# A change to a kernel

A Trainium2 kernel in raw Bass. Each change is traced through the code before it is run; then its result is given, and at the end why.

## The inputs

From the reference program:

~~~python
D_MODEL = 1024
BATCH = 1
SEQ = 256
DEPTH = 2
GRID_W = 64
CTX_LEN = 256
N_EVEN = (DEPTH + 1) // 2
N_ODD = DEPTH // 2
EPS = 1e-6
CONV_CH = D_MODEL // 2
CONV_W = 3
NA_HEADS = 8
NA_HEAD_DIM = D_MODEL // 2 // NA_HEADS
NA_DIM = NA_HEADS * NA_HEAD_DIM
WIN_H = 8
WIN_W = 16
EVEN_IN = 3 * CONV_CH + 3 * NA_DIM
EVEN_OUT = CONV_CH + NA_DIM
RET_HEADS = 4
RET_QK_DIM = D_MODEL // RET_HEADS
RET_V_DIM = 2 * RET_QK_DIM
RET_CHUNK = 128
RET_QK = RET_HEADS * RET_QK_DIM
RET_V = RET_HEADS * RET_V_DIM
ODD_IN = 2 * RET_QK + 2 * RET_V
ROPE_BASE = 10000.0
N_GROUPS = 4
EXPERTS_PER_GROUP = 8
EXPERT_HIDDEN = D_MODEL // 4
TOP_K_IN_GROUP = 2
GROUP_HIDDEN = EXPERTS_PER_GROUP * EXPERT_HIDDEN
kernel_name = 'hybrid_dit_shortconv_natten_retnet_hmoe'
_drawn_inputs = setup_inputs
def setup_inputs(seed: int = 0) -> dict:
    key = jax.random.key(seed)
    ks = jax.random.split(key, 24)
    f32 = jnp.float32
    D = D_MODEL
    def nrm(k, shape, s):
        return jax.random.normal(k, shape, f32) * s
    decay_base = -(5.0 + jnp.arange(RET_HEADS, dtype=f32)) * math.log(2.0)
    return {
        'x': nrm(ks[0], (BATCH, SEQ, D), 1.0),
        'c': nrm(ks[1], (BATCH, D), 1.0),
        'ctx': nrm(ks[2], (BATCH, CTX_LEN, D), 1.0),
        'c_ctx': nrm(ks[3], (D,), 1.0),
        'ada_w': nrm(ks[4], (DEPTH, D, 6 * D), 0.5 * D ** -0.5),
        'ada_b': nrm(ks[5], (DEPTH, 6 * D), 0.02),
        'norm1_g': 1.0 + nrm(ks[6], (DEPTH, D), 0.02),
        'norm2_g': 1.0 + nrm(ks[7], (DEPTH, D), 0.02),
        'w_in_e': nrm(ks[8], (N_EVEN, D, EVEN_IN), D ** -0.5),
        'conv_w': nrm(ks[9], (N_EVEN, CONV_W, CONV_CH), CONV_W ** -0.5),
        'na_rpb': nrm(ks[10], (N_EVEN, NA_HEADS, 2 * WIN_H - 1, 2 * WIN_W - 1), 0.1),
        'w_out_e': nrm(ks[11], (N_EVEN, EVEN_OUT, D), EVEN_OUT ** -0.5),
        'w_in_o': nrm(ks[12], (N_ODD, D, ODD_IN), D ** -0.5),
        'ret_decay_f': decay_base + nrm(ks[13], (N_ODD, RET_HEADS), 0.05),
        'ret_decay_b': decay_base + nrm(ks[14], (N_ODD, RET_HEADS), 0.05),
        'w_out_o': nrm(ks[15], (N_ODD, RET_V, D), RET_V ** -0.5),
        'router_gw': nrm(ks[16], (DEPTH, D, N_GROUPS), D ** -0.5),
        'router_gb': nrm(ks[17], (DEPTH, N_GROUPS), 0.01),
        'router_ew': nrm(ks[18], (DEPTH, D, N_GROUPS * EXPERTS_PER_GROUP), D ** -0.5),
        'router_eb': nrm(ks[19], (DEPTH, N_GROUPS * EXPERTS_PER_GROUP), 0.01),
        'moe_w1': nrm(ks[20], (DEPTH, N_GROUPS, D, GROUP_HIDDEN), D ** -0.5),
        'moe_w3': nrm(ks[21], (DEPTH, N_GROUPS, D, GROUP_HIDDEN), D ** -0.5),
        'moe_w2': nrm(ks[22], (DEPTH, N_GROUPS, GROUP_HIDDEN, D), EXPERT_HIDDEN ** -0.5),
        'final_g': 1.0 + nrm(ks[23], (D,), 0.02),
    }
def setup_inputs(seed=0):
    import zlib
    import numpy as np
    out = dict(_drawn_inputs(seed))
    spreads = {}
    factors = {'norm1_g': 3.565,
     'norm2_g': 3.814,
     'na_rpb': 36.029,
     'router_gb': 27.945,
     'router_eb': 18.453,
     'final_g': 8.645}
    for name, (base, spread) in spreads.items():
        noise = np.random.default_rng([zlib.crc32(name.encode()), seed]).standard_normal(out[name].shape)
        drawn = base * np.exp(spread * noise) if base else spread * noise
        out[name] = jnp.asarray(drawn.astype(out[name].dtype))
    for name, factor in factors.items():
        out[name] = (out[name] * factor).astype(out[name].dtype)
    return out
~~~

## The kernel

This version passes the check below. Parts that the changes do not touch are left out, as marked.

~~~python
from contextlib import ExitStack
import numpy as np
import concourse.bass as bass
from concourse import mybir
F32 = mybir.dt.float32
F32R = mybir.dt.float32r
U32 = mybir.dt.uint32
I32 = mybir.dt.int32
ALU = mybir.AluOpType
ACT = mybir.ActivationFunctionType
AX_X = mybir.AxisListType.X
P = 128
D = 1024
# ... lines 14 to 21 left out
R_HEADS = 4
# ... lines 23 to 37 left out
BANKS = 8
# ... lines 39 to 49 left out
def shape_constants():
# ... lines 51 to 71 left out
    parts = [dist, np.maximum(dist, 0), np.maximum(-dist, 0)]
# ... lines 73 to 85 left out
def plan_jobs():
    jobs = {}
    n = 0
    def add(*name):
        nonlocal n
        jobs[name] = n
        n += 1
# ... lines 93 to 99 left out
        for half in range(2):
# ... lines 101 to 139 left out
        n += EXPERTS * PER_EXPERT
    experts(0)
    for t in range(2):
# ... lines 143 to 157 stand in the diff
        if h + 1 < R_HEADS:
            add("rq", h + 1)
        for t in range(2):
            add("ro", h, t)
        if h + 1 < R_HEADS:
            for t in range(2):
                add("rg", h + 1, t)
# ... lines 165 to 179 left out
def split_unit(j):
    return U_GROUPS_E[j // 2] + j % 2 if j < 12 else U_WIN_O + 4 * ((j - 12) // 2) + j % 2
# ... lines 182 to 188 left out
A_HIGH = 12288
# ... lines 190 to 194 left out
A_HOT, A_VALUED = 9216, 10240
A_RQ, A_RK, A_RV, A_RG, A_RY, A_RD = 0, 512, 1536, 3584, 4608, 8704
# ... lines 197 to 202 stand in the diff
     decay_f, decay_b, w_out_o, router_gw, router_gb, router_ew, router_eb, moe_w1, moe_w3, moe_w2,
     final_g) = ins
    shape_c, ret_c = consts
    stack = ExitStack()
    with stack:
        def sb(name, shape, dt=F32):
            return stack.enter_context(nc.sbuf_tensor(name, shape, dt))
        def sem(name):
            return stack.enter_context(nc.semaphore(name))
        mod_rows_d = nc.dram_tensor("mod_rows_d", [12, 2, D], F32).ap()
        h2_d = [nc.dram_tensor(f"h2_d{l}", [TILES[l] * P, D], F32).ap() for l in range(2)]
        table_d = [nc.dram_tensor(f"table_d{l}", [TILES[l] * P * EXPERTS, 1], U32).ap() for l in range(2)]
        y_d = [nc.dram_tensor(f"y_d{l}", [TILES[l] * P * 4, D // 2], F32).ap() for l in range(2)]
        def both_types(name, shape):
            with nc.sbuf_tensor(name + "_parts", shape, F32R) as parts:
                pass
            return sb(name, shape), parts
        ring, ring_parts = both_types("ring", [P, RING, UNIT])
        arena, arena_parts = both_types("arena", [P, ARENA])
        res = sb("res", [P, 4, D])
        hT, hT_parts = both_types("hT", [P, KC, 4 * P])
        bc_gate, gate_parts = both_types("bc_gate", [P, 2, D])
        con = sb("con", [P, CONST_N])
        gate_parts = gate_parts[:, :, :].rearrange("p s (a n) -> p (s a) n", n=512)
        crow = bc_gate[0:16, 0, 0:P]
        csil = bc_gate[0:16, 0, P:2 * P]
        cwrow = bc_gate[0:12, 0, 2 * P:3 * P]
# ... lines 230 to 253 left out
        def A(at, *shape):
            n = 1
            for s in shape:
                n *= s
            v = arena[:, at:at + n]
            if len(shape) == 2:
                v = v.rearrange("p (a b) -> p a b", b=shape[1])
            if len(shape) == 3:
                v = v.rearrange("p (a b c) -> p a b c", b=shape[1], c=shape[2])
            return v
# ... lines 264 to 266 left out
        free_s = [sem(f"psum_free{b}") for b in range(BANKS)]
# ... lines 268 to 272 left out
        s_zero = sem("zeroed")
        s_stored = [sem(f"mod_rows_stored{i}") for i in range(2)]
# ... lines 275 to 281 stand in the diff
        s_mixed = sem("mixer_added")
        s_h2, s_h2_out = sem("h2_ready"), sem("h2_stored")
        s_rw = sem("router_in")
        s_gap, s_rexp = sem("router_gap_ready"), sem("router_exp_ready")
        s_members, s_addr = sem("members_ready"), sem("addresses_ready")
# ... lines 287 to 293 left out
        s_y_in, s_comb = [sem(f"expert_rows_in{t}") for t in range(4)], sem("tile_combined")
# ... lines 295 to 303 left out
        s_dve, s_pool = sem("vector_step"), sem("gpsimd_step")
# ... lines 305 to 308 left out
        def bank(n):
            return banks[n % BANKS]
        def job(*name):
            return JOBS[name]
        def begin(eng, n, turn=0):
            if isinstance(turn, int):
                v = n // BANKS + 2 * turn
                if v > 0:
                    eng.wait_ge(free_s[n % BANKS], v)
            else:
                eng.wait_ge(free_s[n % BANKS], turn * 2 + n // BANKS)
        def done(eng, n, turn=0):
            eng.wait_ge(full_s[n % BANKS], turn * 2 + (n // BANKS + 1))
        def taken(eng, n, turn=0):
            eng.wait_ge(free_s[n % BANKS], turn * 2 + (n // BANKS + 1))
        def arrived(eng, n, turn=0):
            eng.wait_ge(arrived_s[n % RING], turn * 16 + 16 * (n // RING + 1))
        def unit(n):
            return ring[:, n % RING, :]
        def parts(n):
            return ring_parts[:, n % RING, :]
# ... lines 330 to 337 left out
        stored_value = []
# ... lines 339 to 375 left out
        def high_rows(layer, k):
            if k < 4:
                return gate_parts[:, k:k + 2, :]
            at = A_HIGH + 512 * (k - 4) if layer == 0 else A_HIGH_ODD[k // 2 - 2]
# ... lines 380 to 386 left out
        def _(sp):
# ... lines 388 to 499 left out
            for t in range(2):
                sp.wait_ge(s_fin, t + 1)
                sp.dma_start(out[0, t * P:(t + 1) * P, :], A(A_Y[t] + D, D)).then_inc(s_out, 16)
            sp.wait_ge(s_out, 32)
        @block.gpsimd
        def _(pool):
            steps = [0]
            def step(ins):
                steps[0] += 1
                ins.then_inc(s_pool, 1)
                pool.wait_ge(s_pool, steps[0])
            for i, d in enumerate((decay_f, decay_b)):
                pool.dma_start(dec[:, 4 * i:4 * i + 4], bass.AP(d.tensor, 0, [[0, P], [1, R_HEADS]])
# ... lines 513 to 516 left out
            def load_ada_rows(a):
                layer, q = ada_name(a)
                for s in range(2):
                    pool.dma_start(ada_rows[s:P:32, a % 2, 0, :],
                                   ada_b[layer, q * D:(q + 1) * D].rearrange("(j n) -> j n", n=256)
# ... lines 522 to 526 left out
            def store_mod_rows(a):
                taken(pool, job("ada", *ada_name(a)))
                if a % 6 >= 2:
                    for s in range(2):
                        pool.dma_start(mod_rows_d[a, s].rearrange("(j n) -> j n", n=256),
                                       mod_rows[s:P:32, a % 2, :]).then_inc(s_stored[a % 2], 16)
            def broadcast(to, a, landed):
                pool.wait_ge(s_stored[a % 2], stored_value[a])
                src = bass.AP(mod_rows_d.tensor, a * 2 * D, [[0, P], [1, 2 * D]])
                pool.dma_start(to, src).then_inc(landed, 16)
            load_ada_rows(0)
            load_ada_rows(1)
            def low_rows(layer, t):
                cols = slice(t * P, (t + 1) * P)
                pool.wait_ge(s_high_rows, 4 * layer + t + 1)
                for k in (0, 2):
# ... lines 543 to 548 stand in the diff
            for t in range(4):
                low_rows(0, t)
            for a in range(2, 4):
                store_mod_rows(a)
                load_ada_rows(a + 2)
            for r in range(ROWS):
                for i in range(ROWS):
                    src = bass.AP(rpb_rev.tensor, (i - r + 7) * 31 - 48, [[1, GRID_W], [15 * 31, HEADS], [1, GRID_W]])
# ... lines 557 to 561 left out
            gate_rows = bc_gate[:, :, :].rearrange("p s d -> p (s d)")
            done(pool, job("v", 3))
            broadcast(gate_rows, 2, s_gate)
            def router_weights(layer):
# ... lines 566 to 569 left out
                pool.dma_start(rb[:, 0:GROUPS], bass.AP(router_gb.tensor, layer * GROUPS, [[0, P], [1, GROUPS]])
                               ).then_inc(s_rw, 16)
                pool.dma_start(rb[:, GROUPS:36], bass.AP(router_eb.tensor, layer * EXPERTS, [[0, P], [1, EXPERTS]])
# ... lines 573 to 579 left out
            def scale_and_shift(layer):
                if layer == 0:
                    taken(pool, job("s", 4 * HEADS - 1))
                else:
                    done(pool, job("ryT", R_HEADS - 1, 1))
                broadcast(A(A_BCA, 2 * D), 6 * layer + 4, s_ab)
# ... lines 586 to 592 stand in the diff
                n0 = job("moe", layer)
                rows_out = nt * P * 4
                done(pool, job("rT", layer, nt - 1, 1))
                pool.wait_ge(s_h2_out, 64 if layer == 0 else 96)
                pool.wait_ge(s_idx, layer + 1)
                def gather(expert, u, copies):
                    pool.tensor_copy(gnow[0:S, u:u + 1], gidx[0:S, bass.ds(expert, 1)]).then_inc(s_now, 1)
                    pool.wait_ge(s_now, copies)
                    pool.sem_inc(s_pool_seen, 1)
                    pool.indirect_dma_start(
                        A(A_XG + u * D, D)[0:S, :], None, h2_d[layer],
                        bass.IndirectOffsetOnAxis(gnow[0:S, u:u + 1], 0),
                        bounds_check=nt * P - 1, oob_is_err=False).then_inc(s_gath[u], 16)
                def scatter(expert, u, turn, copies):
                    taken(pool, n0 + PER_EXPERT * u + 3, turn)
                    pool.tensor_copy(snow[0:2 * S, u:u + 1], sidx[0:2 * S, bass.ds(expert, 1)]).then_inc(s_now, 1)
                    pool.wait_ge(s_now, copies)
                    pool.sem_inc(s_pool_seen, 1)
                    pool.indirect_dma_start(
                        y_d[layer], bass.IndirectOffsetOnAxis(snow[0:2 * S, u:u + 1], 0),
# ... lines 613 to 630 left out
            def overflow(layer):
# ... lines 632 to 636 left out
                with pool.If(count > S):
                    pool.wait_ge(s_addr, layer + 1)
# ... lines 639 to 646 left out
                    with pool.Fori(0, passes) as b:
                        with pool.Fori(0, EXPERTS) as e:
                            n = b * EXPERTS + e
                            for half in range(2):
                                pool.dma_start(
                                    ov_table[half * S:(half + 1) * S, :],
                                    table_d[layer].rearrange("(r e) a -> r (e a)", e=EXPERTS)[
                                        bass.ds(b * S + S, S), bass.ds(e, 1)],
# ... lines 655 to 657 left out
                            pool.indirect_dma_start(A(A_XG, D)[0:S, :], None, h2_d[layer],
                                                    bass.IndirectOffsetOnAxis(ov_idx[0:S, 0:1], 0),
# ... lines 660 to 663 left out
                            pool.indirect_dma_start(y_d[layer], bass.IndirectOffsetOnAxis(ov_idx[0:2 * S, 1:2], 0),
# ... lines 665 to 672 left out
            scale_and_shift(0)
            store_mod_rows(10)
# ... lines 675 to 685 stand in the diff
            scale_and_shift(1)
            experts(1)
            overflow(1)
            pool.dma_start(A(A_SQUARES, D), bass.AP(final_g.tensor, 0, [[0, P], [1, D]])).then_inc(s_fin_g, 16)
        @block.scalar
        def _(act):
# ... lines 692 to 699 left out
            def mean_squares(tiles, squares, wait=None):
                for t in tiles:
                    if wait:
                        wait(t)
                    act.activation(squares or A(A_Y[t], D), res[:, t, :], ACT.Square, accum_out=stat[:, 0, t:t + 1]).then_inc(s_ms, 1)
# ... lines 705 to 714 left out
            def high_weights(*js):
                for j in js:
                    n = split_unit(j)
                    arrived(act, n)
                    room(act, n + 2)
                    act.activation(parts(n + 2), unit(n), ACT.Copy).then_inc(arrived_s[(n + 2) % RING], 16)
            def turn_rows(layer, tiles):
                for t in tiles:
# ... lines 723 to 727 left out
                        ins = act.activation(hT[:, k, t * P:(t + 1) * P], bank(n)[:, k * P:(k + 1) * P], ACT.Identity,
                                             bias=modT[:, layer, 0, k, s:s + 1], scale=modT[:, layer, 1, k, s:s + 1])
# ... lines 730 to 736 stand in the diff
            turn_rows(0, range(4))
            high_weights(1, 2)
            for ch in range(4):
# ... lines 740 to 743 left out
                act.activation(A(A_CONV, 512), bank(n)[:, :], ACT.Copy).then_inc(free_s[n % BANKS], 1)
                high_weights(*((3,), (4, 5), (6, 7), (8, 9))[ch])
            for ch in range(4):
                n = job("q", ch)
                done(act, n)
                act.activation(A(A_Q, 4, 512)[:, ch, :], bank(n)[:, :], ACT.Copy).then_inc(free_s[n % BANKS], 1)
            high_weights(10, 11)
            for ch in range(4):
                n = job("k", ch)
                done(act, n)
                act.activation(A(A_K, 4, 512)[:, ch, :], bank(n)[:, :], ACT.Copy).then_inc(free_s[n % BANKS], 1)
            for t in range(4):
                n = job("v", t)
                done(act, n)
                act.activation(A(A_V, 4, 512)[:, t, :], bank(n)[:, :], ACT.Copy).then_inc(free_s[n % BANKS], 1)
            def turned(i):
                n = job("pt", i)
                h, qt = divmod(i, 4)
                keys = 4 if qt < 2 else 2
                done(act, n)
                act.activation(A(A_PT + (i // 2 % 2) * 1024, 4, SEQ)[:, 0:keys, (qt % 2) * P:(qt % 2 + 1) * P],
                               bank(n)[:, 0:keys * P].rearrange("p (k q) -> p k q", q=P), ACT.Copy
                               ).then_inc(free_s[n % BANKS], 1)
# ... lines 767 to 774 left out
            def expert_rows_turned(layer):
                nt = TILES[layer]
                base = 0 if layer == 0 else 4
                for tiles in NORM2_GROUPS[layer]:
                    mean_squares(tiles, A(A_SQUARES, D), wait=lambda t: act.wait_ge(s_mixed, base + t + 1))
                    roots(tiles[0], tiles[-1] + 1)
                for t in range(nt):
                    n = job("rT", layer, t, 0)
                    done(act, n)
                    act.activation(hT[:, 0:4, t * P:(t + 1) * P],
                                   bank(n)[:, :].rearrange("p (k q) -> p k q", q=P), ACT.Copy
                                   ).then_inc(free_s[n % BANKS], 1)
# ... lines 787 to 791 left out
            def experts(layer):
                S = SLOTS[layer]
                n0 = job("moe", layer)
                with act.Fori(0, TURNS) as it:
                    for u in range(EPI):
# ... lines 797 to 799 left out
                        act.activation(A(A_XGT + b * 512, KC * S), bank(n)[:, 0:KC * S], ACT.Copy).then_inc(free_s[n % BANKS], 1)
# ... lines 801 to 804 left out
                        act.activation(A(A_HIDT + b * 128, 2 * S), bank(n + 2)[:, 0:2 * S], ACT.Copy
                                       ).then_inc(free_s[(n + 2) % BANKS], 1)
            def overflow(layer):
# ... lines 808 to 811 left out
                with act.If(count > S):
                    for u in range(EPI):
                        act.wait_ge(s_scat[u], 16 * (TURNS * (layer + 1) + 1))
                    with act.Fori(0, (TILES[layer] * P // S - 1) * EXPERTS) as n:
                        act.wait_ge(o("p1"), n + 1)
                        act.activation(A(A_XGT, KC * S), banks[0][:, 0:KC * S], ACT.Copy).then_inc(o("a1"), 1)
# ... lines 818 to 821 left out
                        act.activation(A(A_HIDT, 2 * S), banks[2][:, 0:2 * S], ACT.Copy).then_inc(o("a3"), 1)
                        act.wait_ge(o("y"), n + 2)
                        act.activation(A(A_YS, 512)[0:2 * S, :], banks[3][0:2 * S, :], ACT.Copy).then_inc(o("a4"), 1)
# ... lines 825 to 827 left out
            def weigh_first(layer, t):
                act.wait_ge(s_y_in[t], 16 * (layer + 1))
                y = A(A_Y[t], D)
                act.activation(y, y, ACT.Copy, scale=gates[:, 0, t:t + 1]).then_inc(s_first, 1)
            def combined(base):
                return lambda t: act.wait_ge(s_comb, base + t + 1)
            high_weights(12, 13)
            for t in range(3):
                weigh_first(0, t)
            mean_squares(range(2), None, combined(0))
# ... lines 838 to 854 stand in the diff
                ins.then_inc(s_rexps, 1)
            tab = lambda k: A(A_RTAB + 512 * k, 512)
            for h in range(R_HEADS):
                for ch in range(2):
                    n = job("rk", h, ch)
                    done(act, n)
                    act.activation(A(A_RK, 2, 512)[:, ch, SEQ:512], bank(n)[:, SEQ:512], ACT.Copy).then_inc(s_ctx_keys, 1)
# ... lines 862 to 871 left out
                                    bias=dec[:, 32 + h:33 + h]))
                mark(act.activation(A(A_EXP, 512), tab(0), ACT.Exp, scale=dec[:, h:h + 1],
# ... lines 874 to 883 stand in the diff
                    done(act, n)
                    if t:
# ... lines 886 to 889 left out
                if h + 1 < R_HEADS:
                    high_weights(22 + 6 * h, 23 + 6 * h)
                    silu_gate(h + 1)
                for t in range(2):
                    n = job("ryT", h, t)
                    done(act, n)
                    act.activation(A(A_RY, 16, SEQ)[:, 4 * h:4 * h + 4, t * P:(t + 1) * P],
                                   bank(n)[:, :].rearrange("p (k q) -> p k q", q=P), ACT.Copy
                                   ).then_inc(free_s[n % BANKS], 1)
# ... lines 899 to 907 left out
        def _(pe):
# ... lines 909 to 936 left out
            def mod_turn(layer, q):
                a = 6 * layer + q
                n = job("modT", layer, q)
                begin(pe, n)
# ... lines 941 to 948 left out
            def turn_rows(layer, tiles):
                for t in tiles:
                    pe.wait_ge(s_xn, 4 * layer + t + 1)
                    for half in range(2):
                        n = job("hT", layer, t, half)
                        begin(pe, n)
                        xn = A(norm_place(layer, t), D)
                        for k in range(4):
                            turn(n, bank(n)[:, k * P:(k + 1) * P], xn[:, (4 * half + k) * P:(4 * half + k + 1) * P], P, k == 3)
            def rows_ready(layer, tiles):
                pe.wait_ge(s_rows, 4 * layer + tiles[-1] + 1)
                pe.wait_ge(s_low_rows, 4 * layer + tiles[-1] + 1)
# ... lines 961 to 964 left out
            def w_parts(j, k, c0, w):
                n = split_unit(j)
                return tuple(parts(i)[:, 256 * k + c0:256 * k + c0 + w] for i in (n + 2, n))
# ... lines 968 to 974 stand in the diff
            def by_rows(n, layer, j, t):
                product(n, bank(n)[:, :], [p for k in range(KC) for p in three(
                    row_parts(layer, k, t * P, P),
                    tuple(two_units(split_unit(j) + i, k) for i in (2, 0)))])
            for ch in range(4):
                for m, name in enumerate(("ac", "ax", "ab")):
                    n = job(name, ch)
                    j = 3 * (ch // 2) + m
                    begin(pe, n)
                    weights_ready(j)
                    by_weights(n, 0, j, P * (ch % 2), 0, 4 * P, bank(n)[:, :])
            for name, j0 in (("q", 6), ("k", 8)):
                ada(0, j0 // 2 - 1)
                for ch in range(4):
                    n = job(name, ch)
                    begin(pe, n)
                    weights_ready(j0 + ch // 2)
# ... lines 992 to 996 left out
            for t in range(4):
                n = job("v", t)
                begin(pe, n)
                weights_ready(11)
                by_rows(n, 0, 10, t)
            def scores(i):
                h, qt = divmod(i, 4)
# ... lines 1004 to 1065 left out
            def route(layer):
                S = SLOTS[layer]
                nt = TILES[layer]
                for t in range(nt):
                    pe.wait_ge(s_h2, (0 if layer == 0 else 4) + t + 1)
                    for half in range(2):
                        n = job("rT", layer, t, half)
                        begin(pe, n)
                        for k in range(4):
                            at = (4 * half + k) * P
# ... lines 1076 to 1108 left out
                for i in range(2 * nt):
                    for half in range(2):
                        at = 4 * (i // nt) + i % nt
# ... lines 1112 to 1155 left out
            def overflow(layer):
# ... lines 1157 to 1162 left out
                with pe.If(count > S):
# ... lines 1164 to 1166 left out
                    with pe.Fori(0, total) as n:
# ... lines 1168 to 1175 left out
                        for k in range(KC):
                            for w in range(2):
                                ins = pe.matmul(banks[1][S * w:S * (w + 1), 0:HIDDEN],
                                                A(A_XGT + S * k, S), unit(w)[:, 256 * k:256 * (k + 1)],
# ... lines 1180 to 1188 left out
                        for k in range(2):
                            for w in range(2):
                                ins = pe.matmul(banks[3][S * w:S * (w + 1), :], A(A_HIDT + S * k, S),
                                                unit(2)[:, D * k + 512 * w:D * k + 512 * (w + 1)],
# ... lines 1193 to 1198 left out
            def ret_q(h):
                n = job("rq", h)
                begin(pe, n)
                weights_ready(12 + 6 * h)
                for ch in range(2):
                    by_weights(n, 1, 12 + 6 * h, P * ch, 0, SEQ, bank(n)[:, SEQ * ch:SEQ * (ch + 1)], mark=(ch == 1))
            def ret_g(h):
                weights_ready(15 + 6 * h)
                for t in range(2):
                    n = job("rg", h, t)
                    begin(pe, n)
# ... lines 1210 to 1218 stand in the diff
                for ch in range(2):
                    n = job("rk", h, ch)
# ... lines 1221 to 1231 stand in the diff
                pe.wait_ge(s_ctx_keys, 2 * (h + 1))
                for a in range(2):
                    n = job("rs", h, a)
                    begin(pe, n)
# ... lines 1236 to 1240 left out
                if h + 1 < R_HEADS:
                    ret_q(h + 1)
                for t in range(4):
                    taken(pe, job("rv", h, t))
                for a in range(2):
                    taken(pe, job("rs", h, a))
                for t in range(2):
                    n = job("ro", h, t)
                    begin(pe, n)
                    product(n, bank(n)[:, :], [(A(A_RD, 4, SEQ)[:, kt, t * P:(t + 1) * P], A(A_RV, 4, 512)[:, kt, :])
                                               for kt in range(4)])
                if h + 1 < R_HEADS:
                    ret_g(h + 1)
                else:
# ... lines 1255 to 1257 left out
                    for i in range(4):
                        begin(pe, job("wo", 1, i // 2, i % 2))
# ... lines 1260 to 1277 left out
        def _(dve):
            steps = [0]
            def step(ins):
                steps[0] += 1
                ins.then_inc(s_dve, 1)
                dve.wait_ge(s_dve, steps[0])
            tt, ts, stt = dve.tensor_tensor, dve.tensor_scalar, dve.scalar_tensor_tensor
# ... lines 1285 to 1287 left out
            dve.tensor_copy(cvec[:, :, 0:2], bank(n)[:, 0:16].rearrange("p (s k) -> p k s", s=2)).then_inc(free_s[n % BANKS], 1)
            n = job("cwT")
            done(dve, n)
            dve.tensor_copy(cwT[:, :], bank(n)[:, 0:12]).then_inc(free_s[n % BANKS], 1)
# ... lines 1292 to 1299 left out
            tt(dec[:, 24:32], dec[:, 24:32], dec[:, 32:40], ALU.mult).then_inc(s_dec, 1)
# ... lines 1301 to 1305 left out
            def reciprocal_roots(a, b):
# ... lines 1307 to 1309 left out
                ts(stat[:, 0, a:b], stat[:, 0, a:b], 1.0 / D, EPS, ALU.mult, ALU.add).then_inc(s_rstd, 1)
# ... lines 1311 to 1317 left out
            def mod_block(layer, q):
# ... lines 1319 to 1324 left out
                if a >= 2 and stored_value[a - 2]:
                    dve.wait_ge(s_stored[a % 2], stored_value[a - 2])
                if q in (2, 3):
                    done(dve, job("modT", layer, q - 2))
                if q in (1, 4):
                    step(stt(rows, bank(n)[:, 0:256], 1.0, bias, ALU.add, ALU.add))
                    tt(rows, rows, ada_rows[:, a % 2, 1, :], ALU.mult).then_inc(free_s[n % BANKS], 1)
                else:
                    tt(rows, bank(n)[:, 0:256], bias, ALU.add).then_inc(free_s[n % BANKS], 1)
            def mod_columns(layer, q):
                n = job("modT", layer, q)
                done(dve, n)
                dve.tensor_copy(modT[:, layer, q, :, :].rearrange("p (j h) s -> p h j s", h=2),
                                bank(n)[:, 0:256].rearrange("p (h j r) -> p h j r", h=2, j=4)[:, :, :, 0:2]
                                ).then_inc(free_s[n % BANKS], 1)
# ... lines 1340 to 1348 left out
            def turn_rows(layer, t):
# ... lines 1350 to 1357 left out
                ins.then_inc(free_s[n % BANKS], 1)
# ... lines 1359 to 1367 left out
            def low_weights(*js):
                for j in js:
                    n = split_unit(j)
                    arrived(dve, n + 2)
                    tt(parts(n), unit(n), parts(n + 2), ALU.subtract).then_inc(s_low, 1)
# ... lines 1373 to 1383 left out
            for ch in range(4):
# ... lines 1385 to 1387 left out
                tt(padded[:, :, 1:SEQ + 1], A(A_CONV, 2, SEQ), bank(n)[:, :].rearrange("p (s t) -> p s t", s=2),
                   ALU.mult).then_inc(free_s[n % BANKS], 1)
# ... lines 1390 to 1395 left out
                tt(A(A_YC, 4, 512)[:, ch, :], total.rearrange("p s t -> p (s t)"), bank(n)[:, :], ALU.mult
                   ).then_inc(free_s[n % BANKS], 1)
# ... lines 1398 to 1409 left out
            def attention_scores(i):
# ... lines 1411 to 1416 left out
                if qt < 2:
# ... lines 1418 to 1420 left out
                    ts(p[:, SEQ:512], bank(n)[:, SEQ:512], scale, None, ALU.mult).then_inc(free_s[n % BANKS], 1)
                else:
                    ts(p, bank(n)[:, 0:SEQ], scale, None, ALU.mult).then_inc(free_s[n % BANKS], 1)
# ... lines 1424 to 1430 left out
            def head_out(j):
# ... lines 1432 to 1435 left out
                dve.tensor_copy(hT[b:b + HEAD_DIM, h // 2, s * SEQ:(s + 1) * SEQ], bank(n)[b:b + HEAD_DIM, 0:SEQ]
                                ).then_inc(free_s[n % BANKS], 1)
# ... lines 1438 to 1450 left out
            def add_mixer(layer, i):
# ... lines 1452 to 1456 left out
                tt(tmp, bank(n)[:, :], bc_gate[:, t // 2, cols], ALU.mult).then_inc(free_s[n % BANKS], 1)
# ... lines 1458 to 1463 left out
            def modulated(layer, t):
                h2 = A(A_H2[layer] + t * D, D)
                step(stt(h2, res[:, t, :], stat[:, 2, t:t + 1], A(A_BCA + t // 2 * D, D), ALU.mult, ALU.mult))
                tt(h2, h2, A(A_BCB + t // 2 * D, D), ALU.add).then_inc(s_h2, 1)
            def h2_turned(layer, t):
                n = job("rT", layer, t, 1)
                done(dve, n)
                dve.tensor_copy(hT[:, 4:8, t * P:(t + 1) * P], bank(n)[:, :].rearrange("p (k q) -> p k q", q=P)
                                ).then_inc(free_s[n % BANKS], 1)
            def route(layer):
# ... lines 1474 to 1513 left out
                ins.then_inc(free_s[n % BANKS], 1)
                n = job("logits", layer)
                done(dve, n)
                tt(logit, bank(n)[:, 0:64 * nt].rearrange("p (t c) -> p t c", c=64)[:, :, 0:36],
                   rb[:, :].unsqueeze(1).to_broadcast([P, nt, 36]), ALU.add).then_inc(free_s[n % BANKS], 1)
                taken(dve, n)
                step(dve.tensor_reduce(m0, logit[:, :, 0:GROUPS], AX_X, ALU.max))
                tt(gap, logit[:, :, 0:GROUPS], wide(m0, GROUPS), ALU.subtract).then_inc(s_gap, 1)
# ... lines 1522 to 1530 left out
                tt(gap2, m2, m1, ALU.subtract).then_inc(s_gap, 1)
# ... lines 1532 to 1537 left out
                tt(member, first, second, ALU.add).then_inc(s_members, 1)
# ... lines 1539 to 1564 left out
                stt(place, ranks, float(EXPERTS), const("idx_expert").unsqueeze(1).to_broadcast([P, nt, EXPERTS]),
                    ALU.mult, ALU.add).then_inc(free_s[n % BANKS], 1)
# ... lines 1567 to 1569 left out
                ts(table[0:2 * S, :], bank(n)[0:2 * S, 0:EXPERTS], float(NO_ID), None, ALU.add).then_inc(free_s[n % BANKS], 1)
# ... lines 1571 to 1575 left out
                for k, hot in enumerate((first, second)):
                    step(tt(scratch[:, k], place, hot, ALU.mult))
                step(dve.tensor_reduce(where, scratch, AX_X, ALU.add))
                step(dve.tensor_copy(addr[:, :, 0:nt], where))
                ts(table[:, 0:8], const("ids"), float(NO_ID), None, ALU.add).then_inc(s_addr, 1)
            def experts(layer):
                S = SLOTS[layer]
                n0 = job("moe", layer)
                with dve.Fori(0, TURNS) as it:
                    for u in range(EPI):
# ... lines 1586 to 1588 left out
                        tt(A(A_HID + b * 256, 256)[0:S, :], bank(n + 1)[S:2 * S, 0:HIDDEN],
                           A(A_SL + b * 256, 256)[0:S, :], ALU.mult).then_inc(free_s[(n + 1) % BANKS], 1)
                        done(dve, n + 3, it)
                        dve.wait_ge(s_scat[u], it * 16 + 16 * (TURNS * layer + 1))
                        dve.tensor_copy(A(A_YS + u * 512, 512)[0:2 * S, :], bank(n + 3)[0:2 * S, :]).then_inc(free_s[(n + 3) % BANKS], 1)
            def overflow(layer):
# ... lines 1595 to 1598 left out
                with dve.If(count > S):
                    with dve.Fori(0, (TILES[layer] * P // S - 1) * EXPERTS) as n:
                        dve.wait_ge(o("ix"), n * 32 + 32)
                        ts(ov_idx[0:S, 0:1], ov_table[0:S, :], 1, None, ALU.logical_shift_right)
                        ts(ov_idx[0:2 * S, 1:2], ov_table[0:2 * S, :], 2.0, const("half")[0:2 * S, layer:layer + 1],
                           ALU.mult, ALU.add).then_inc(o("idx"), 1)
                        dve.wait_ge(o("a2"), n + 1)
# ... lines 1606 to 1616 stand in the diff
            for i in range(8):
                add_mixer(0, i)
                if i in AFTER_WO:
# ... lines 1620 to 1634 left out
            low_weights(12, 13)
            combine(0, 0)
            combine(0, 1)
# ... lines 1638 to 1651 stand in the diff
                ra, rb_ = A(A_RTMP, SEQ), A(A_RTMP + SEQ, SEQ)
                step(tt(ra, ps, rope(ch, 0), ALU.mult))
                step(tt(rb_[0:64, :], ps[64:128, :], rope(ch, 1)[0:64, :], ALU.mult))
                ins = tt(rb_[64:128, :], ps[0:64, :], rope(ch, 1)[64:128, :], ALU.mult)
                step(ins)
                ins = tt(to, ra, rb_, ALU.add)
                if last:
                    ins.then_inc(free_s[n % BANKS], 1)
# ... lines 1660 to 1662 left out
            def rotate_q(h):
                n = job("rq", h)
                done(dve, n)
# ... lines 1666 to 1675 stand in the diff
                    n = job("rk", h, ch)
                    done(dve, n)
                    dve.wait_ge(s_ctx_keys, 2 * h + ch + 1)
# ... lines 1679 to 1683 left out
                tt(dk, dk, e, ALU.add).then_inc(s_factors, 1)
                dc = A(A_RD + 512, 512)
                dve.wait_ge(s_rexps, 4 * h + 4)
                tt(dc, dc, e, ALU.add).then_inc(s_factors, 1)
                dve.wait_ge(s_factors, 2 * h + 2)
                if h + 1 < R_HEADS:
                    low_weights(*range(18 + 6 * h, 22 + 6 * h))
                for a in range(2):
# ... lines 1692 to 1694 left out
                    stt(d, bank(n)[:, :], float(R_QK) ** -0.5, d, ALU.mult, ALU.mult).then_inc(free_s[n % BANKS], 1)
                if h + 1 < R_HEADS:
                    rotate_q(h + 1)
                for t in range(2):
# ... lines 1699 to 1702 left out
                    dve.wait_ge(s_yroot, 2 * i + 2)
                    step(dve.reciprocal(soft[:, 6 + t:7 + t], soft[:, 4 + t:5 + t]))
# ... lines 1705 to 1713 stand in the diff
                    reciprocal_roots(0, 1)
                    dve.wait_ge(s_ab, 64)
# ... lines 1716 to 1723 left out
            combine(1, 0)
            combine(1, 1)
            for t in range(2):
# ... lines 1727 to 1729 left out
                stt(A(A_Y[t] + D, D), res[:, t, :], stat[:, 2, t:t + 1], A(A_SQUARES, D), ALU.mult, ALU.mult
# ... lines 1731 to 1734 left out
def kernel(**inputs):
# ... lines 1736 to 1741 left out
    def declare(name, a):
        arrays[name] = a
        return nc.dram_tensor(name, a.shape, _mybir.dt.from_np(a.dtype), kind="ExternalInput").ap()
# ... lines 1745 to 1755 left out
~~~

## The check

Each version is built for the chip and then run in the instruction-level simulator with its race detector on. The run must end, and the outputs must be finite and agree with the reference within bounds. A version can fail by a data race, a semaphore race, a deadlock, NaN or inf, wrong values, a read of memory that it has not written, or a refusal by the build. The simulator fills memory that was never written with NaN and refuses most reads of bytes that still belong to an earlier tile.

## Change 1, to the kernel above

~~~diff
--- before.py
+++ after.py
@@ -143,15 +143,17 @@
         for half in range(2):
             add("hT", 1, t, half)
     add("rq", 0)
+    for t in range(2):
+        add("rg", 0, t)
+    for t in range(2):
+        add("rv", 0, t)
     for t in range(2, 4):
         for half in range(2):
             add("hT", 1, t, half)
-    for t in range(2):
-        add("rg", 0, t)
     for h in range(R_HEADS):
         for c in range(2):
             add("rk", h, c)
-        for t in range(4):
+        for t in range(0 if h else 2, 4):
             add("rv", h, t)
         for a in range(2):
             add("rs", h, a)
@@ -197,6 +199,7 @@
 A_RTAB, A_ROPE, A_RTMP, A_RG_ODD, A_EXP = 9728, 12288, 13312, 13824, 14848
 A_XN1 = (6144, 13824)
 A_HIGH_ODD = (11264, 7680)
+A_GATE_C = (13312, 14848)
 A_Y = (0, 2048, 4096, 8704)
 def backbone(nc, ins, consts, out):
     (x, c, ctx_in, c_ctx, ada_w, ada_b, norm1_g, norm2_g, w_in_e, conv_w, rpb_rev, w_out_e, w_in_o,
@@ -275,7 +278,7 @@
         s_gate, s_ab = sem("gate_rows_in"), sem("scale_and_shift_in")
         s_high_rows, s_low_rows = sem("high_rows_ready"), sem("low_rows_ready")
         s_rows = sem("split_rows_ready")
-        s_low = sem("low_weights_ready")
+        s_low, s_low_v = sem("low_weights_ready"), sem("low_value_weights_ready")
         s_wout = sem("output_weights_read")
         s_scores, s_exp, s_probs = sem("scores_ready"), sem("exp_ready"), sem("probs_ready")
         s_max = sem("max_ready")
@@ -543,6 +546,11 @@
                     ins = pool.tensor_tensor(hT_parts[:, k:k + 2, cols], hT[:, k:k + 2, cols],
                                              high_rows(layer, k)[:, :, cols], ALU.subtract)
                 ins.then_inc(s_low_rows, 1)
+            def low_values(h):
+                for j in (16 + 6 * h, 17 + 6 * h):
+                    n = split_unit(j)
+                    arrived(pool, n + 2)
+                    pool.tensor_tensor(parts(n), unit(n), parts(n + 2), ALU.subtract).then_inc(s_low_v, 1)
             for a in range(2):
                 store_mod_rows(a)
                 load_ada_rows(a + 2)
@@ -586,7 +594,15 @@
                 broadcast(A(A_BCB, 2 * D), 6 * layer + 3, s_ab)
             def second_gate(layer):
                 pool.wait_ge(s_mixed, 4 if layer == 0 else 6)
-                broadcast(gate_rows, 6 * layer + 5, s_gate)
+                if layer == 0:
+                    pool.wait_ge(s_addr, 1)
+                    for at, s_, c0, n in ((None, 0, 0, D), (A_GATE_C[0], 1, 0, D // 2), (A_GATE_C[1], 1, D // 2, D // 2)):
+                        pool.wait_ge(s_stored[1], stored_value[5])
+                        to = bc_gate[:, 0, :] if at is None else A(at, n)
+                        pool.dma_start(to, bass.AP(mod_rows_d.tensor, (5 * 2 + s_) * D + c0, [[0, P], [1, n]])
+                                       ).then_inc(s_gate, 16)
+                else:
+                    broadcast(gate_rows, 11, s_gate)
             def experts(layer):
                 S = SLOTS[layer]
                 nt = TILES[layer]
@@ -675,11 +691,15 @@
             experts(0)
             overflow(0)
             pool.dma_start(A(A_ROPE, 4 * SEQ), ret_c[:, 6 * SEQ:RET_N]).then_inc(s_rope_in, 16)
-            low_rows(1, 0)
+            for t in range(2):
+                low_rows(1, t)
             pool.wait_ge(s_comb, 4)
             pool.dma_start(A(A_RTAB, 6 * SEQ), ret_c[:, 0:6 * SEQ]).then_inc(s_ret_in, 16)
-            for t in range(1, 4):
+            low_values(0)
+            for t in range(2, 4):
                 low_rows(1, t)
+            for h in range(1, R_HEADS):
+                low_values(h)
             done(pool, job("rv", R_HEADS - 1, 3))
             broadcast(gate_rows, 8, s_gate)
             router_weights(1)
@@ -730,7 +750,7 @@
                     ins.then_inc(free_s[n % BANKS], 1)
                     taken(act, n)
                     if layer:
-                        act.wait_ge(s_comb, 4)
+                        act.wait_ge(s_comb, 2)
                     act.activation(gate_parts[:, :, t * P:(t + 1) * P], hT[:, 0:4, t * P:(t + 1) * P],
                                    ACT.Copy).then_inc(s_high_rows, 1)
             high_weights(0)
@@ -838,17 +858,23 @@
             roots(0, 2)
             weigh_first(0, 3)
             turn_rows(1, range(2))
+            high_weights(14, 15)
             mean_squares(range(2, 4), None, combined(0))
             roots(2, 4)
-            high_weights(14, 15)
+            high_weights(16, 17)
             def silu_gate(h):
                 for t in range(2):
                     n = job("rg", h, t)
                     done(act, n)
                     act.activation(ret_gate(h)[:, t, :], bank(n)[:, :], ACT.Silu).then_inc(free_s[n % BANKS], 1)
+            def keep_values(h, tiles):
+                for t in tiles:
+                    n = job("rv", h, t)
+                    done(act, n)
+                    act.activation(A(A_RV, 4, 512)[:, t, :], bank(n)[:, :], ACT.Copy).then_inc(free_s[n % BANKS], 1)
+            silu_gate(0)
+            keep_values(0, range(2))
             turn_rows(1, range(2, 4))
-            high_weights(16, 17)
-            silu_gate(0)
             acts = [0]
             def mark(ins):
                 acts[0] += 1
@@ -874,10 +900,7 @@
                                     bias=dec[:, 36 + h:37 + h]))
                 if h + 1 < R_HEADS:
                     high_weights(*range(18 + 6 * h, 22 + 6 * h))
-                for t in range(4):
-                    n = job("rv", h, t)
-                    done(act, n)
-                    act.activation(A(A_RV, 4, 512)[:, t, :], bank(n)[:, :], ACT.Copy).then_inc(free_s[n % BANKS], 1)
+                keep_values(h, range(0 if h else 2, 4))
                 for t in range(2):
                     i = 2 * h + t
                     n = job("ro", h, t)
@@ -968,7 +991,13 @@
             def three(a, b):
                 return [(a[0], b[0]), (a[0], b[1]), (a[1], b[0])]
             def weights_ready(j):
-                pe.wait_ge(s_low, j + 1)
+                h, m = divmod(j - 12, 6)
+                if j < 12:
+                    pe.wait_ge(s_low, j + 1)
+                elif m < 4:
+                    pe.wait_ge(s_low, 12 + 4 * h + m + 1)
+                else:
+                    pe.wait_ge(s_low_v, 2 * h + m - 4 + 1)
             def by_weights(n, layer, j, c0, t0, w, to, mark=True):
                 product(n, to, [p for k in range(KC) for p in three(w_parts(j, k, c0, P), row_parts(layer, k, t0, w))],
                         mark=mark)
@@ -1210,9 +1239,16 @@
                     by_rows(n, 1, 14 + 6 * h, t)
             turn_rows(1, range(2))
             rows_ready(1, range(2))
+            def ret_v(h, tiles):
+                weights_ready(17 + 6 * h)
+                for t in tiles:
+                    n = job("rv", h, t)
+                    begin(pe, n)
+                    by_rows(n, 1, 16 + 6 * h, t)
             ret_q(0)
+            ret_g(0)
+            ret_v(0, range(2))
             turn_rows(1, range(2, 4))
-            ret_g(0)
             rows_ready(1, range(2, 4))
             turned_out = lambda k: A(A_RY, 16, SEQ)[:, k, :]
             for h in range(R_HEADS):
@@ -1221,11 +1257,7 @@
                     begin(pe, n)
                     weights_ready(13 + 6 * h)
                     by_weights(n, 1, 13 + 6 * h, P * ch, 0, 4 * P, bank(n)[:, :])
-                weights_ready(17 + 6 * h)
-                for t in range(4):
-                    n = job("rv", h, t)
-                    begin(pe, n)
-                    by_rows(n, 1, 16 + 6 * h, t)
+                ret_v(h, range(0 if h else 2, 4))
                 taken(pe, job("rq", h))
                 for ch in range(2):
                     taken(pe, job("rk", h, ch))
@@ -1606,11 +1638,17 @@
                         tt(A(A_HID, 256)[0:S, :], banks[1][S:2 * S, 0:HIDDEN], A(A_SL, 256)[0:S, :], ALU.mult
                            ).then_inc(o("d2"), 1)
             def combine(layer, t):
-                dve.wait_ge(s_gate, 32 * (layer + 1))
+                dve.wait_ge(s_gate, (64, 96)[layer])
                 dve.wait_ge(s_first, 4 * layer + t + 1)
                 y = A(A_Y[t], 2, D)
                 step(stt(y[:, 0, :], y[:, 1, :], gates[:, 1, t:t + 1], y[:, 0, :], ALU.mult, ALU.add))
-                step(tt(y[:, 0, :], y[:, 0, :], bc_gate[:, t // 2, :], ALU.mult))
+                if t < 2:
+                    step(tt(y[:, 0, :], y[:, 0, :], bc_gate[:, 0, :], ALU.mult))
+                else:
+                    for i in range(2):
+                        half = y[:, 0, D // 2 * i:D // 2 * (i + 1)]
+                        ins = tt(half, half, A(A_GATE_C[i], D // 2), ALU.mult)
+                    step(ins)
                 tt(res[:, t, :], res[:, t, :], y[:, 0, :], ALU.add).then_inc(s_comb, 1)
             dve.wait_ge(s_gate, 16)
             dve.wait_ge(s_ab, 32)
@@ -1638,14 +1676,14 @@
             reciprocal_roots(0, 2)
             normed(1, 0)
             normed(1, 1)
-            combine(0, 2)
-            combine(0, 3)
             turn_rows(1, 0)
             turn_rows(1, 1)
+            combine(0, 2)
+            low_weights(14, 15)
+            combine(0, 3)
             reciprocal_roots(2, 4)
             normed(1, 2)
             normed(1, 3)
-            low_weights(14, 15)
             tab = lambda k: A(A_RTAB + 512 * k, 512)
             rope = lambda ch, k: A(A_ROPE + (2 * ch + k) * SEQ, SEQ)
             def rotate(to, ps, ch, n, last):
@@ -1666,10 +1704,9 @@
                 for ch in range(2):
                     rotate(A(A_RQ, 2, SEQ)[:, ch, :], bank(n)[:, SEQ * ch:SEQ * (ch + 1)], ch, n, ch == 1)
             dve.wait_ge(s_rope_in, 16)
+            rotate_q(0)
             turn_rows(1, 2)
             turn_rows(1, 3)
-            rotate_q(0)
-            low_weights(16, 17)
             dve.wait_ge(s_ret_in, 16)
             for h in range(R_HEADS):
                 for ch in range(2):
@@ -1705,9 +1742,7 @@
                     g = ret_gate(h)[:, t, :]
                     taken(dve, job("rg", h, t))
                     stt(g, bank(n)[:, :], soft[:, 6 + t:7 + t], g, ALU.mult, ALU.mult).then_inc(free_s[n % BANKS], 1)
-                if h + 1 < R_HEADS:
-                    low_weights(22 + 6 * h, 23 + 6 * h)
-            dve.wait_ge(s_gate, 48)
+            dve.wait_ge(s_gate, 80)
             for i in range(4):
                 add_mixer(1, i)
                 if i == 1:
~~~

### Trace

**Step 1. Diff in order.**
- `plan_jobs`: `rg(0)` and `rv(0,0..1)` move before `hT(1,2..3)`. `rv` for h=0 then resumes at t=2.
- `A_GATE_C = (13312, 14848)`: two arena areas of 512 floats.
- New semaphore `s_low_v`.
- Pool `low_values(h)`: low halves of weights 16+6h and 17+6h.
- `second_gate(0)`: three DMAs (`bc_gate` row 0 and the two arena halves), plus a wait on `s_addr`.
- Pool order: `low_rows(1,0..1)`, `s_comb`≥4, RTAB, `low_values(0)`, `low_rows(1,2..3)`, `low_values(1..3)`.
- ACT: `s_comb` wait 4→2, with `high_weights(14..17)`, `silu_gate(0)` and `keep_values(0,0..1)` moved earlier.
- PE: `weights_ready` split over two semaphores; `ret_g(0)` and `ret_v(0,0..1)` earlier.
- DVE: new `s_gate` thresholds, split gate multiply, reordered combines, turns and `rotate_q(0)`, and low weights 16, 17, 22+6h and 23+6h removed.

**Step 2. `s_gate` counts.** The first broadcast gives 16. `second_gate(0)` adds 48, making 64; broadcast 8 makes 80; broadcast 11 makes 96. DVE waits 16, 64, 80, 96. Can a later DMA fill the wait for 64? Broadcast 8 is issued only after `done(pool, job("rv", 3, 3))`, and `rv` follows `s_comb`≥4, so DVE has passed 64. Only the full total of the three is waited on, which is sound with three DMAs in flight. Broadcast 11 follows `s_mixed`≥6, after DVE's wait for 80.

**Step 3. DMA shapes.** The source offset is `(5*2+s_)*D + c0`: row 5, type 0 whole, type 1 as columns 0..511 and 512..1023. `mod_rows_d` is [12,2,D], so this matches `t // 2`. `combine` reads `bc_gate[:, 0, :]` for t=0,1 and `A_GATE_C[i]` over half i for t=2,3. The two halves are written by consecutive `tt`s and only the second is stepped. VectorE is a strict FIFO and the two halves are disjoint, so the step on the second follows the first.

**Step 4. May `gate_parts` be overwritten at `s_comb`≥2?** Layer 1 high rows cover both rows of `bc_gate`. Row 0 is read by `combine(0,0)` and `combine(0,1)`, the first two `s_comb` increments. Row 1 is neither read by combine nor written by `second_gate(0)`. All DMA writes landed before `combine(0,0)` passed 64, so the reduced wait is enough.

**Step 5. Arena lifetimes of the gate halves.** They are [13312,13824) and [14848,15360). `A_XN1` begins at 6144 and 13824; a row of 1024 at the latter ends at 14848, exactly between the halves. `A_ROPE` ends at 13312. `A_RTMP` is 13312: its first layer 1 writer, `rotate_q(0)`, follows `combine(0,3)` on DVE. `A_EXP` is 14848: ACT reaches it after `mean_squares(range(2, 4), None, combined(0))`, hence after `s_comb`≥4. Do routing or expert buffers of layer 0 touch these halves? Their offsets are left out. Routing scratch has the `s_addr` wait, whose increment is at the end of `route`; the expert offsets cannot be checked.

**Step 6. Could `s_addr` deadlock Pool?** The call of `second_gate` is not printed. `scale_and_shift(0)`, `store_mod_rows(10)` and `experts(0)` stand consecutively, so the call is likely inside unprinted lines of `experts`. There `s_idx` is already waited on, and DVE raises `s_addr` before its own `experts`. No printed cycle exists.

**Step 7. Early high rows.** `A_HIGH_ODD` covers [11264,12288) and [7680,8704). DVE may now fill these before `combine(0,2)` and `combine(0,3)`. `A_Y[2]` is [4096,6144), `A_Y[3]` is [8704,10752): no overlap. RTAB is [9728,11264), also clear, and it still follows `s_comb`≥4.

**Step 8. Early values and gate.** `A_RV` tiles 0 and 1 are [1536,2560), over Y[0] and Y[1]; `ret_gate(0)`, apparently at `A_RG`, would be [3584,4608), over Y[1] and Y[2]. ACT writes both only after waiting for `s_comb`≥4. `A_RQ` [0,512) is written by DVE over ACT's squares in Y[0], after the `s_ms` and root exchange for tiles 0 and 1.

**Step 9. Ring capacity.** RING is not printed. `arrived` adds 16 per turn (one pass of the ring), banks add 2 per turn (16 jobs, 4 per expert as `+ 3` shows), so there are 4 experts per turn. Overflow uses `unit(0)`, `unit(1)` and `unit(2)`, three units per expert: RING is 12. Pairs 12/13, 14/15 and 16/17 use 4 slots each, exactly 12. Would `high_weights(16, 17)` before `turn_rows(1, range(2, 4))` wait for `rk(0)`? No: its slots held expert units.

**Step 10. Low weight counts.** DVE's total after 12..15 is 16. `weights_ready(15)` waits 12+0+3+1=16. In h=0 the loop adds 18..21, giving 20: `weights_ready(21)` wants 20, `weights_ready(18)` 17. The last, h=3: `weights_ready(33)` wants 28=16+12. `s_low_v`: `weights_ready(17+6h)` wants 2h+2; 2, 4, 8 for h=0, 1, 3; Pool supplies two per h. `arrived(pool, n + 2)` waits for ACT's copy, which itself read `unit(n)`, so the in-place write of `parts(n)` is ordered. The next ring round for these slots needs `rv(h,3)`, hence `s_low_v`. The operands are all SBUF, legal for Pool.

**Step 11. Job and bank order.** Relative to `hT(1,0,0)`=0: hT 0..3, rq 4, rg 5,6, rv 7,8, hT 9..12, rk 13,14, rv 15,16, rs 17,18. PE issues that order. `rv(0,1)` needs bank 0 freed by hT tile 0. `hT(1,3,1)` is 12, bank 4, which needs rq freed: `rotate_q(0)` now precedes DVE's `turn_rows(1, 2)`. `rk` reuses banks 5 and 6 after `silu_gate(0)`; `rv(0,2)` reuses bank 7 after `keep_values(0, range(2))`.

**Step 12. Wait cycle at the start of layer 1.** ACT turns tiles 0 and 1, then splits 14 and 15. DVE turns, runs `combine(0,2)`, `low_weights(14, 15)`, `combine(0,3)`. ACT's later waits for 3 and 4 follow its split, and `weigh_first(0, 3)` is earlier. Pool does low rows 0,1, passes `s_comb`≥4, waits for 16/17 from ACT, then frees PE's `ret_v`; ACT takes it and turns 2 and 3. Pool's `low_rows(1,2)` comes after. No cycle. For h=1, ACT splits 22/23 after `ro(0)`, which does not need `rv(1)`.

**Step 13. Removed waits.** Low weights 22/23 leave DVE, and their `arrived` wait goes with them to Pool. ROPE is loaded before `rotate_q(0)`, guarded by `s_rope_in`≥16. `normed(1,2)` reuses an xn area only after DVE `turn_rows(1,0)` and `(1,1)` have seen PE finish.

**Step 14. Weighing.** No printed line shows a fault. The riskiest new access is the gate half at 13312, parked through the experts of layer 0; `s_addr` guards its start and the `step(ins)` in `combine` guards its end, while expert offsets stay unseen. The next riskiest is the `gate_parts` overwrite, closed by `act.wait_ge(s_comb, 2)` with row 1 unused. The forecast is a pass.

Verdict before the run: it passes the check (chance of passing: 82 in 100).

### Result

The version passed the check.

## Why change 1 passed

A near version failed with a data race:

~~~text
RaceCondition: Single-core race (core 0)
WRITE(arena) without proper synchronization with prior op READ(arena) which is DVE instruction #358, but this WRITE is only synchronized with DVE instructions through #354. The current op is SDMA packets on SWDGE queue 0 (qPoolDynamic) engines 0,1,2,3,4,5,6,7,8,9,10,11,12,13,14,15 (#84 on engine 0).
Prior Instruction I-6624 : DVE TensorCopy wait:S[vector_step]>=134 out=[dt.uint32@addr_set:[[8, 128], [1, 8]]] in=[dt.float32@arena_set+13784:[[15360, 128], [1, 8]]]  update:S[vector_step]++1
[cut]
~~~

From that version to this one:

~~~diff
--- before.py
+++ after.py
@@ -596,4 +596,5 @@
                 pool.wait_ge(s_mixed, 4 if layer == 0 else 6)
                 if layer == 0:
+                    pool.wait_ge(s_addr, 1)
                     for at, s_, c0, n in ((None, 0, 0, D), (A_GATE_C[0], 1, 0, D // 2), (A_GATE_C[1], 1, D // 2, D // 2)):
                         pool.wait_ge(s_stored[1], stored_value[5])
@@ -1704,7 +1705,7 @@
                     rotate(A(A_RQ, 2, SEQ)[:, ch, :], bank(n)[:, SEQ * ch:SEQ * (ch + 1)], ch, n, ch == 1)
             dve.wait_ge(s_rope_in, 16)
+            rotate_q(0)
             turn_rows(1, 2)
             turn_rows(1, 3)
-            rotate_q(0)
             dve.wait_ge(s_ret_in, 16)
             for h in range(R_HEADS):
~~~

The version most easily breaks where `second_gate(0)` parks gate columns in the arena while layer 0 routing still uses it. `A_GATE_C[0]` is 13312, so its 512 floats are [13312, 13824). The message shows a DVE TensorCopy reading 8 floats from `arena_set+13784`, that is 13784 to 13791, into `addr_set`. This is `step(dve.tensor_copy(addr[:, :, 0:nt], where))` with nt = 4.

In the near version Pool's printed waits in `second_gate` were `s_mixed` and `s_stored[1]`. The message says the SDMA write was ordered only through DVE #354, not the read #358. Now `pool.wait_ge(s_addr, 1)` precedes the DMAs. DVE increments `s_addr` on the `ts(table[:, 0:8], ...)` after that copy, and `step` has already waited for the copy. The deciding rule, from the message, is that a DMA write must be ordered after the earlier read of those bytes.

The other differing line matters by the job count. `hT(1,3,1)` comes eight jobs after `rq(0)`, so it needs the bank that `rotate_q(0)` frees. With `rotate_q(0)` after `turn_rows(1, 3)`, DVE and PE would likely wait on each other. That is not run: the near version stopped at the race.

On a chip. No chip run of this version is shown, and a pass in the simulator leaves that open.

The trace in hindsight. The forecast was right. Step 5 decided it: it found both parked ranges and closed the routing scratch with the `s_addr` wait. Step 11 also found that job 12, `hT(1,3,1)`, reuses the bank of job 4, which `rotate_q(0)` frees, and that `rotate_q(0)` now precedes `turn_rows(1, 2)`. Recounted, both hold, though job 12 belongs to tile 3, so the count only requires `rotate_q(0)` to come before `turn_rows(1, 3)`.

Step 6 guesses where `second_gate` is called. Step 5 leaves the layer 0 expert offsets open, step 8 takes `ret_gate(0)` at `A_RG` as apparent, and steps 9 and 13 lean on left-out ring and `turn_rows` lines. The pass settles for the simulator that nothing in the expert phase races with the parked halves and that Pool's `s_addr` wait closes no cycle.

To carry over. When a DMA destination moves into a shared arena, find the last reader of those bytes in the preceding phase and check that the issuing queue waits on a semaphore raised after that read. When jobs are reordered, recount which earlier job must free each bank.
